# Sliding-window attention: both key blocks of a band folded into one 128-wide row before the exponential, then split again after the transpose

A Trainium2 kernel in raw Bass, reviewed for correctness before it was run.

## The reference

~~~python
import jax, jax.numpy as jnp
from jax import lax
import numpy as np
D_MODEL = 1024
BATCH = 1
SEQ = 2048
DEPTH = 1
CONV_GROUPS = 16
CONV_GROUP_DIM = 64
D_CONV = CONV_GROUPS * CONV_GROUP_DIM
CONV_WIDTH = 3
N_Q_HEADS = 16
N_KV_HEADS = 2
HEAD_DIM = 64
Q_PER_KV = N_Q_HEADS // N_KV_HEADS
D_ATTN = N_Q_HEADS * HEAD_DIM
D_KV = N_KV_HEADS * HEAD_DIM
WINDOW = 128
BLOCK = 128
D_MIX = D_CONV + D_ATTN
D_IN_PROJ = 4 * D_CONV + 2 * D_ATTN + 2 * D_KV
SPLIT_POINTS = (D_CONV, 2 * D_CONV, 3 * D_CONV, 4 * D_CONV,
                4 * D_CONV + D_ATTN,
                4 * D_CONV + D_ATTN + D_KV,
                4 * D_CONV + D_ATTN + 2 * D_KV)
RMS_EPS = 1e-5
kernel_name = "hybrid_shortconv_swa_sink_alibi_parallel"
def rms_norm(x, gain):
    xf = x.astype(jnp.float32)
    y = xf * lax.rsqrt(jnp.mean(xf * xf, axis=-1, keepdims=True) + RMS_EPS)
    return (y * gain.astype(jnp.float32)).astype(x.dtype)
def alibi_slopes(n_heads):
    return jnp.exp2(-8.0 * jnp.arange(1, n_heads + 1, dtype=jnp.float32) / n_heads)
def short_conv(u, w):
    k = w[:, None, :].astype(u.dtype)
    return lax.conv_general_dilated(
        u, k, window_strides=(1,), padding=[(CONV_WIDTH - 1, 0)],
        dimension_numbers=("NWC", "WIO", "NWC"), feature_group_count=u.shape[-1])
def sliding_window_attention(q, k, v, sinks):
    bsz, seq, _ = q.shape
    nb = seq // BLOCK
    q = q.reshape(bsz, nb, BLOCK, N_KV_HEADS, Q_PER_KV, HEAD_DIM)
    k = k.reshape(bsz, nb, BLOCK, N_KV_HEADS, HEAD_DIM)
    v = v.reshape(bsz, nb, BLOCK, N_KV_HEADS, HEAD_DIM)
    pad = ((0, 0), (1, 0), (0, 0), (0, 0), (0, 0))
    k_band = jnp.concatenate([jnp.pad(k, pad)[:, :-1], k], axis=2)
    v_band = jnp.concatenate([jnp.pad(v, pad)[:, :-1], v], axis=2)
    scores = jnp.einsum("bnqhgd,bnkhd->bnhgqk", q, k_band).astype(jnp.float32)
    scores = scores * (HEAD_DIM ** -0.5)
    qi = jnp.arange(BLOCK)
    kj = jnp.arange(2 * BLOCK)
    dist = BLOCK + qi[:, None] - kj[None, :]
    key_pos = jnp.arange(nb)[:, None] * BLOCK - BLOCK + kj[None, :]
    valid = ((dist >= 0) & (dist < WINDOW))[None, :, :] & (key_pos >= 0)[:, None, :]
    slopes = alibi_slopes(N_Q_HEADS).reshape(N_KV_HEADS, Q_PER_KV)
    alibi = -slopes[:, :, None, None] * dist.astype(jnp.float32)
    scores = jnp.where(valid[None, :, None, None], scores + alibi[None, None], -jnp.inf)
    sink = sinks.astype(jnp.float32).reshape(N_KV_HEADS, Q_PER_KV)[None, None, :, :, None, None]
    m = jnp.maximum(jnp.max(scores, axis=-1, keepdims=True), sink)
    p = jnp.exp(scores - m)
    denom = jnp.sum(p, axis=-1, keepdims=True) + jnp.exp(sink - m)
    probs = (p / denom).astype(v.dtype)
    out = jnp.einsum("bnhgqk,bnkhd->bnqhgd", probs, v_band)
    return out.reshape(bsz, seq, D_ATTN)
def setup_inputs(seed: int = 0) -> dict:
    key = jax.random.key(seed)
    ks = jax.random.split(key, 10)
    f32 = jnp.float32
    x = jax.random.normal(ks[0], (BATCH, SEQ, D_MODEL), f32)
    norm_in = 1.0 + 0.1 * jax.random.normal(ks[1], (DEPTH, D_MODEL), f32)
    w_in = jax.random.normal(ks[2], (DEPTH, D_MODEL, D_IN_PROJ), f32) * D_MODEL ** -0.5
    conv_w = jax.random.normal(ks[3], (DEPTH, CONV_WIDTH, D_CONV), f32) * CONV_WIDTH ** -0.5
    attn_sinks = jax.random.normal(ks[4], (DEPTH, N_Q_HEADS), f32)
    norm_conv_out = 1.0 + 0.1 * jax.random.normal(ks[5], (DEPTH, D_CONV), f32)
    norm_attn_out = 1.0 + 0.1 * jax.random.normal(ks[6], (DEPTH, D_ATTN), f32)
    w_out = jax.random.normal(ks[7], (DEPTH, D_MIX, D_MODEL), f32) * D_MIX ** -0.5
    norm_final = 1.0 + 0.1 * jax.random.normal(ks[8], (D_MODEL,), f32)
    return {"x": x, "norm_in": norm_in, "w_in": w_in, "conv_w": conv_w,
            "attn_sinks": attn_sinks, "norm_conv_out": norm_conv_out,
            "norm_attn_out": norm_attn_out, "w_out": w_out, "norm_final": norm_final}
def reference(x, norm_in, w_in, conv_w, attn_sinks, norm_conv_out, norm_attn_out, w_out, norm_final):
    for layer in range(DEPTH):
        h = rms_norm(x, norm_in[layer])
        proj = jnp.einsum("bsd,de->bse", h, w_in[layer])
        cb, cc, cu, gate_c, q, k, v, gate_a = jnp.split(proj, SPLIT_POINTS, axis=-1)
        conv_y = cb * short_conv(cc * cu, conv_w[layer])
        conv_y = rms_norm(conv_y, norm_conv_out[layer]) * jax.nn.silu(gate_c)
        attn_y = sliding_window_attention(q, k, v, attn_sinks[layer])
        attn_y = rms_norm(attn_y, norm_attn_out[layer]) * jax.nn.silu(gate_a)
        mixed = jnp.concatenate([conv_y, attn_y], axis=-1)
        x = x + jnp.einsum("bse,ed->bsd", mixed, w_out[layer])
    return rms_norm(x, norm_final)
_drawn_inputs = setup_inputs
def setup_inputs(seed=0):
    import zlib
    import numpy as np
    out = dict(_drawn_inputs(seed))
    spreads = {}
    factors = {}
    for name, (base, spread) in spreads.items():
        noise = np.random.default_rng([zlib.crc32(name.encode()), seed]).standard_normal(out[name].shape)
        drawn = base * np.exp(spread * noise) if base else spread * noise
        out[name] = __import__('jax').numpy.asarray(drawn.astype(out[name].dtype))
    for name, factor in factors.items():
        out[name] = (out[name] * factor).astype(out[name].dtype)
    return out
~~~

## The kernel before

This version passed the check below.

Parts that the change does not touch are left out, as marked.

~~~python
from contextlib import ExitStack
import concourse.bass as bass
from concourse import mybir
F32 = mybir.dt.float32
F32R = mybir.dt.float32r
I32 = mybir.dt.int32
ALU = mybir.AluOpType
ACT = mybir.ActivationFunctionType
P = 128
SEQ, D_MODEL = 2048, 1024
KT = D_MODEL // P
HEADS, KV_HEADS, HD = 16, 2, 64
TILES = D_MODEL // P
PER_KV = TILES // KV_HEADS
BLOCK = 128
HALVES = 2
HALF = SEQ // HALVES
CHUNK = 512
CHUNKS = HALF // CHUNK
HBLK = HALF // BLOCK
UNIT_BLK = 2
UNITS = HBLK // UNIT_BLK
XT = HALF // P
TT = SEQ // P
MIX_KT = 2 * TILES
EPS = 1e-5
MASKED = -1e30
QSCALE = HD ** -0.5
Q, C, U, B, GC, GA = range(6)
TILE_JOBS = 6
HALF_TILES = 2 + TILE_JOBS * TILES
AHEAD = 2
LOAD_AHEAD = 3
RING = 3
HALF_JOBS = HALF_TILES * CHUNKS
KV_JOBS = 2 * CHUNKS
ITER_JOBS = TILE_JOBS * CHUNKS
JOB_ORDER = [(Q, 0), (Q, 1), (C, 0), (C, 1), (U, 0), (U, 1),
             (B, 0), (GC, 0), (GA, 0), (B, 1), (GC, 1), (GA, 1)]
KV_ORDER = [(0, 0), (1, 0), (0, 1), (1, 1)]
X_AFTER = [(GA, 0), (B, 1), (GC, 1)]
SQUARE_STEPS = 4 * CHUNKS
VECTOR_STEPS = 17
NEWTON = 5
WO_RAW = 3
WO_EARLY = 8
GROUP_KT = 4
# ... lines 48 to 63 left out
BANK_USE = bank_uses()
X_IN_KV = [[(4, 5), (6, 7), (), ()], [(5, 6), (7,), (), ()]]
STAT_GROUPS = [(0, 1), (1, 1), (2, 2), (4, 4)]
def build(nc, x, norm_in, w_in, conv_w, sinks, gain_conv, gain_attn, w_out, norm_final, out):
    ctx, ctx_a, ctx_b = ExitStack(), ExitStack(), ExitStack()
    NH = D_MODEL // CHUNK
    with ctx:
        def sem(name):
            return ctx.enter_context(nc.semaphore(name))
        def sems(name, n):
            return [sem(f"{name}{i}") for i in range(n)]
        def sb(name, shape, dt=F32):
            return ctx_a.enter_context(nc.sbuf_tensor(name, shape, dt))
        def sb_b(name, shape, dt=F32):
            return ctx_b.enter_context(nc.sbuf_tensor(name, shape, dt))
        def pb(name, shape):
            return ctx.enter_context(nc.psum_tensor(name, shape, F32))
        mixed_dram = nc.dram_tensor("mixed", [TT, P, MIX_KT, P], F32, kind="Internal").ap()
        ident = ctx.enter_context(nc.sbuf_tensor("ident", [P, P], F32))
        ones = ctx.enter_context(nc.sbuf_tensor("ones", [P, 1], F32))
        mix_ssq = ctx.enter_context(nc.sbuf_tensor("mix_ssq", [P, 2, TT], F32))
        mix_root = ctx.enter_context(nc.sbuf_tensor("mix_root", [P, 2, TT], F32))
        mix_r = ctx.enter_context(nc.sbuf_tensor("mix_r", [P, 2, TT], F32))
        z_stat = ctx.enter_context(nc.sbuf_tensor("z_stat", [P, 2, 4], F32))
        x_sb = sb("x_sb", [P, 2, D_MODEL])
        gain_in = sb("gain_in", [P, D_MODEL])
        hT_hi = sb("hT_hi", [P, KT, HALF], F32R)
        hT_lo = sb("hT_lo", [P, KT, HALF], F32R)
        w_raw = sb("w_raw", [P, RING, KT, P])
        w_hi = sb("w_hi", [P, RING, KT, P], F32R)
        w_lo = sb("w_lo", [P, RING, KT, P], F32R)
        c_sb = sb("c_sb", [P, CHUNKS, CHUNK])
# ... lines 96 to 107 left out
        ssq_conv = sb("ssq_conv", [P, CHUNKS, CHUNK])
        ssq_attn = sb("ssq_attn", [P, CHUNKS, CHUNK])
        bias = sb("bias", [P, 2, 2, 2 * BLOCK])
        probs = sb("probs", [P, 2, 2, UNIT_BLK, 2 * BLOCK])
        pT_hi = sb("pT_hi", [P, UNIT_BLK, 4 * BLOCK], F32R)
        pT_lo = sb("pT_lo", [P, UNIT_BLK, 4 * BLOCK], F32R)
        o_shift = sb("o_shift", [P, UNIT_BLK, BLOCK])
        smax = sb("smax", [P, 2, 6, 4])
        sink_bc = sb("sink_bc", [P, HEADS])
        sink_now = sb("sink_now", [P, 2, UNIT_BLK])
        conv_sb = sb("conv_sb", [P, TILES, 3])
        gains = sb("gains", [P, 2, TILES])
        x_first = [x_sb[:, 0, :], x_sb[:, 1, :]] + [b[:].rearrange("p a b -> p (a b)") for b in (conv_y, gated, c_sb)] + [
            probs[:, i].rearrange("p h b k -> p (h b k)") for i in range(2)] + [
            cu[:, 0:D_MODEL]]
        vT = tanh_sb
        dist = w_raw[:, 2, 0:2, :].bitcast(I32)
        ROWMAX, MAX, NEGMAX, SINKDIFF, ROWSUM, SINKEXP = range(6)
        job_bank = [pb(f"job_bank{i}", [P, CHUNK]) for i in range(RING)]
        score_bank = [pb(f"score_bank{i}", [P, UNIT_BLK, 2 * BLOCK]) for i in range(2)]
        turn_bank = [pb(f"turn_bank{i}", [P, 4 * BLOCK]) for i in range(2)]
        out_bank = pb("out_bank", [P, UNIT_BLK, 2, BLOCK])
        x_bank = [score_bank[0][:].rearrange("p a b -> p (a b)"), score_bank[1][:].rearrange("p a b -> p (a b)"),
                  turn_bank[0][:], turn_bank[1][:]]
        ctx_a.close()
        wo_raw = sb_b("wo_raw", [P, WO_RAW, D_MODEL])
# ... lines 134 to 140 left out
        gain_final = sb_b("gain_final", [P, D_MODEL])
        ctx.callback(ctx_b.close)
        def wo_part(kt, part):
            return wo_early[:, kt, part, :] if kt < WO_EARLY else wo_late[:, kt - WO_EARLY, part, :]
# ... lines 145 to 183 left out
        v_turned = sem("v_turned")
        v_hi_ready = sem("v_hi_ready")
        v_ready = sem("v_ready")
        q_hi_ready = sem("q_hi_ready")
        scores_done = sem("scores_done")
        scores_read = sem("scores_read")
        unit_begun = sem("unit_begun")
        max_ready = sem("max_ready")
        exp_done = sem("exp_done")
        rinv_ready = sem("rinv_ready")
        probs_ready = sem("probs_ready")
        probs_turned = sem("probs_turned")
        pT_hi_ready = sem("pT_hi_ready")
        pT_ready = sem("pT_ready")
        pv_done = sem("pv_done")
        shifted = sem("shifted")
        attn_ready = sem("attn_ready")
        tanh_ready = sem("tanh_ready")
        gated_ready = sem("gated_ready")
        stored = sems("stored", CHUNKS)
        squares_step = sem("squares_step")
        dve_step = sem("dve_step")
        mix_summed = sem("mix_summed")
        mix_read = sem("mix_read")
        def job_no(hf, it, j, ch):
# ... lines 209 to 223 left out
        def landed_count(hf, it, j):
            return 16 * ((hf * HALF_TILES + 2 + j) // RING + 1) + 16 * (TILE_JOBS // RING) * it
        def unit_no(hf, it, u):
            return hf * UNITS * TILES + u + UNITS * it
        def squares_count(hf, it):
# ... lines 229 to 253 left out
        def _(sp):
# ... lines 255 to 270 left out
            load_first_x(0)
            sp.dma_start(gain_in[:], norm_in.to_broadcast([P, D_MODEL])).then_inc(gain_landed, 16)
            load_first_x(1)
            load_first_x(2)
# ... lines 275 to 277 left out
            for t in range(4, XT):
                load_first_x(t)
            sp.dma_start(sink_bc[:], sinks.to_broadcast([P, HEADS])).then_inc(consts_landed, 16)
            sp.dma_start(conv_sb[:], conv_w).then_inc(consts_landed, 16)
            sp.dma_start(gains[:, 0, :], gain_conv).then_inc(consts_landed, 16)
# ... lines 283 to 285 left out
            for hf in range(HALVES):
                for n in range(LOAD_AHEAD, 2 + LOAD_AHEAD):
                    load_w(hf * HALF_TILES + n)
                def tile(it, g, i4):
# ... lines 290 to 310 left out
                    for k in range(2 * CHUNKS):
# ... lines 312 to 319 left out
                        if last and hf == 1 and k == 0:
                            for ch in range(CHUNKS):
                                sp.wait_ge(stored[ch], 16 * (2 * TILES + 1))
                            load_mix(0, 0)
                            sp.wait_ge(scores_done, unit_no(HALVES, 0, 0))
                            load_mix(1, 1)
                    if last and hf == 0:
# ... lines 327 to 339 left out
            for kt in range(WO_RAW, MIX_KT):
                load_wo(kt)
                if kt == WO_EARLY:
                    for ch in range(CHUNKS):
                        sp.wait_ge(stored[ch], 16 * (2 * HALVES * TILES + 1))
                    sp.wait_ge(mix_summed, HALVES)
                    load_residual(0, 0)
                    load_residual(1, 1)
                    sp.dma_start(gain_final[:], norm_final.to_broadcast([P, D_MODEL])).then_inc(gain_landed, 16)
            with sp.Fori(1, TT // 2) as t2:
                for p in range(2):
                    sp.wait_ge(mix_ready, 2 * t2 + p - 1)
                    load_mix(p, 2 * t2 + p)
                    sp.wait_ge(y_stored[p], 16 * t2)
                    load_residual(p, 2 * t2 + p)
        @block.gpsimd
        def _(pool):
            nc.gpsimd.memset(ident[:], 0.0).then_inc(pool_set, 1)
            nc.gpsimd.memset(ones[:], 1.0)
            nc.gpsimd.memset(cu_halo[:], 0.0)
            nc.gpsimd.memset(keys[:, :, :, 0:BLOCK].bitcast(F32), 0.0)
            nc.gpsimd.memset(vals[:, 0, :, :, :].bitcast(F32), 0.0)
            nc.gpsimd.iota(dist, pattern=[[-1, 2 * BLOCK]], base=BLOCK, channel_multiplier=1)
            pool.wait_ge(pool_set, 1)
            nc.gpsimd.affine_select(out=ident[:], in_=ident[:], compare_op=ALU.not_equal, fill=1.0, base=0,
                                    pattern=[[-1, P]], channel_multiplier=1).then_inc(pool_set, 1)
            pool.wait_ge(bias_set, 1)
            nc.gpsimd.affine_select(out=bias[:], in_=bias[:], compare_op=ALU.is_ge, fill=MASKED, base=BLOCK,
                                    pattern=[[0, 2], [0, 2], [-1, 2 * BLOCK]], channel_multiplier=1
                                    ).then_inc(bias_set, 1)
            pool.wait_ge(bias_set, 2)
            nc.gpsimd.affine_select(out=bias[:], in_=bias[:], compare_op=ALU.is_ge, fill=MASKED, base=-1,
                                    pattern=[[0, 2], [0, 2], [1, 2 * BLOCK]], channel_multiplier=-1
                                    ).then_inc(bias_set, 1)
            pool.wait_ge(bias_set, 3)
            nc.gpsimd.affine_select(out=bias[:, 1], in_=bias[:, 1], compare_op=ALU.is_ge, fill=MASKED,
                                    base=-BLOCK, pattern=[[0, 2], [1, 2 * BLOCK]], channel_multiplier=0
                                    ).then_inc(bias_set, 1)
            for hf in range(HALVES):
                if hf > 0:
                    pool.wait_ge(mix_summed, hf)
                nc.gpsimd.memset(ssq_conv[:], 0.0)
                nc.gpsimd.memset(ssq_attn[:], 0.0).then_inc(squares_step, 1)
                def tile(it, g, i4):
                    def normalise(u):
                        pool.wait_ge(rinv_ready, unit_no(hf, it, u) + 1)
                        nc.gpsimd.tensor_tensor(
                            probs[:, u % 2].rearrange("p h b k -> p (h b) k"),
                            probs[:, u % 2].rearrange("p h b k -> p (h b) k"),
                            smax[:, u % 2, ROWSUM, :].unsqueeze(2).to_broadcast([P, 4, 2 * BLOCK]),
                            ALU.mult).then_inc(probs_ready, 1)
                    def add_squares(src, total, ch, k):
                        pool.wait_ge(squares_step, squares_count(hf, it) + 2 * k)
                        nc.gpsimd.tensor_tensor(square[:], src[:, ch, :], src[:, ch, :],
                                                ALU.mult).then_inc(squares_step, 1)
                        pool.wait_ge(squares_step, squares_count(hf, it) + 2 * k + 1)
                        nc.gpsimd.tensor_tensor(total[:, ch, :], total[:, ch, :], square[:],
                                                ALU.add).then_inc(squares_step, 1)
                    normalise(0)
                    normalise(1)
                    normalise(2)
                    pool.wait_ge(evacuated[job_slot(hf, it, B, 0)], evac_count(hf, it, B, 0))
                    add_squares(conv_y, ssq_conv, 0, 0)
                    normalise(3)
                    pool.wait_ge(attn_ready, unit_no(hf, it, 1) + 2)
                    add_squares(attn_y, ssq_attn, 0, 1)
                    pool.wait_ge(evacuated[job_slot(hf, it, B, 1)], evac_count(hf, it, B, 1))
                    add_squares(conv_y, ssq_conv, 1, 2)
                    pool.wait_ge(attn_ready, unit_no(hf, it, 3) + 2)
                    add_squares(attn_y, ssq_attn, 1, 3)
                tiles_of_half(pool, tile)
# ... lines 411 to 417 left out
        def _(act):
            def split_w(slot, landed, used):
                act.wait_ge(w_landed[slot], landed)
                if used is not None:
                    act.wait_ge(job_done, used)
                nc.scalar.activation(w_hi[:, slot], w_raw[:, slot], ACT.Copy).then_inc(w_hi_ready, 1)
            def square_x(n, source, junk):
                nc.scalar.activation(junk, source, ACT.Square, accum_out=x_stat[:, n % XT, 0:1]
                                     ).then_inc(x_squared, 1)
            def h_hi(hf, t):
                n = hf * XT + t
                for c in range(2):
                    act.wait_ge(x_turned, 2 * n + c + 1)
                    nc.scalar.activation(hT_hi[:, 4 * c:4 * c + 4, t * P:(t + 1) * P],
                                         x_turn_bank(hf, t, c).rearrange("p (k c) -> p k c", c=P),
                                         ACT.Copy).then_inc(h_hi_ready, 1)
            def k_hi(hf, ch):
                slot = BANK_USE["kv", hf, 0, ch] % RING
# ... lines 436 to 445 left out
            def v_copy(hf, ch):
                slot = BANK_USE["kv", hf, 1, ch] % RING
                act.wait_ge(job_done, kv_job_no(hf, 1, ch) + 1)
                nc.scalar.activation(vT[:, ch, :], job_bank[slot][:], ACT.Copy).then_inc(evacuated[slot], 1)
            def split_w_static(n, used=None):
                split_w(n % RING, 16 * (n // RING + 1), used)
            def round_mix(p, t, wait):
                act.wait_ge(mix_landed[p], 8 * (t - p) + 16)
                if wait:
                    act.wait_ge(tile_done, t - 1)
                nc.scalar.activation(mix_hi[:, p], mix_raw[:, p], ACT.Copy).then_inc(mix_hi_ready, 1)
            def round_wo(kt):
                act.wait_ge(wo_landed[kt % WO_RAW], 16 * (kt // WO_RAW + 1))
                nc.scalar.activation(wo_part(kt, 0), wo_raw[:, kt % WO_RAW, :], ACT.Copy).then_inc(wo_hi_ready, 1)
            junk = attn_y[:].rearrange("p a b -> p (a b)")
            for hf in range(HALVES):
# ... lines 462 to 501 left out
                for ch in range(CHUNKS):
                    act.wait_ge(v_turned, hf * CHUNKS + ch + 1)
                    nc.scalar.activation(vals[:, 1 + 4 * ch:5 + 4 * ch, :, 0, :],
                                         turn_bank[ch][:].rearrange("p (b g d) -> p b g d", g=KV_HEADS, d=HD),
                                         ACT.Copy).then_inc(v_hi_ready, 1)
                def tile(it, g, i4):
                    last = isinstance(it, int)
# ... lines 509 to 516 left out
                    def q_hi(ch):
                        act.wait_ge(job_done, job_no(hf, it, Q, ch) + 1)
                        bank = job_bank[job_slot(hf, it, Q, ch)]
                        cols = slice(ch * CHUNK, (ch + 1) * CHUNK)
                        nc.scalar.activation(qs[0:HD, 0, cols], bank[0:HD, :], ACT.Copy, scale=QSCALE)
                        nc.scalar.activation(qs[HD:P, 1, cols], bank[HD:P, :], ACT.Copy, scale=QSCALE
                                             ).then_inc(q_hi_ready, 1)
                    def copy_c(ch):
                        act.wait_ge(job_done, job_no(hf, it, C, ch) + 1)
                        slot = job_slot(hf, it, C, ch)
                        nc.scalar.activation(c_sb[:, ch, :], job_bank[slot][:], ACT.Copy).then_inc(evacuated[slot], 1)
                    def exps(u):
                        act.wait_ge(max_ready, unit_no(hf, it, u) + 1)
                        for c in range(4):
                            nc.scalar.activation(probs[:, u % 2, c // 2, c % 2, :],
                                                 probs[:, u % 2, c // 2, c % 2, :], ACT.Exp,
                                                 bias=smax[:, u % 2, NEGMAX, c:c + 1],
                                                 accum_out=smax[:, u % 2, ROWSUM, c:c + 1])
                        nc.scalar.activation(smax[:, u % 2, SINKEXP, :], smax[:, u % 2, SINKDIFF, :],
                                             ACT.Exp).then_inc(exp_done, 1)
                    def pT_round(u):
                        act.wait_ge(pv_done, unit_no(hf, it, u) + 1)
                        act.wait_ge(probs_turned, unit_no(hf, it, u) + 3)
                        for b in range(UNIT_BLK):
                            nc.scalar.activation(pT_hi[:, b, :], turn_bank[b][:], ACT.Copy).then_inc(pT_hi_ready, 1)
                    def shift(u):
                        act.wait_ge(attn_ready, unit_no(hf, it, u) + 1)
                        act.wait_ge(pv_done, unit_no(hf, it, u) + 2)
                        nc.scalar.activation(o_shift[0:HD], out_bank[HD:P, :, 0, :], ACT.Copy)
                        nc.scalar.activation(o_shift[HD:P], out_bank[0:HD, :, 1, :], ACT.Copy).then_inc(shifted, 1)
                    def tanh_gate(j, ch):
                        if j == GC:
                            act.wait_ge(evacuated[job_slot(hf, it, B, ch)], evac_count(hf, it, B, ch))
                        else:
                            act.wait_ge(gated_ready, gated_count(hf, it, 2 * ch))
                        act.wait_ge(job_done, job_no(hf, it, j, ch) + 1)
                        nc.scalar.activation(tanh_sb[:, ch, :], job_bank[job_slot(hf, it, j, ch)][:], ACT.Tanh,
# ... lines 554 to 631 left out
        def _(dve):
# ... lines 633 to 637 left out
            def split_w(n, slot):
                dve.wait_ge(w_hi_ready, n + 1)
                nc.vector.tensor_tensor(w_lo[:, slot], w_raw[:, slot], w_hi[:, slot].bitcast(F32),
                                        ALU.subtract).then_inc(w_ready, 1)
            def newton(step, r, root, var):
                step(nc.vector.reciprocal(r, root))
# ... lines 644 to 647 left out
            def variance(t, n, count):
                dve.wait_ge(x_squared, n)
                nc.vector.tensor_scalar(x_stat[:, t:t + count, 1:2], x_stat[:, t:t + count, 0:1],
                                        1.0 / D_MODEL, EPS, ALU.mult, ALU.add).then_inc(x_var, 1)
            def x_root(t, n, count):
                dve.wait_ge(x_rooted, n)
                newton(link, *(x_stat[:, t:t + count, i:i + 1] for i in (3, 2, 1)))
            def scale_x(hf, t):
# ... lines 656 to 658 left out
                nc.vector.scalar_tensor_tensor(out=tokens, in0=tokens, scalar=x_stat[:, t, 3:4], in1=gain_in[:],
                                               op0=ALU.mult, op1=ALU.mult).then_inc(x_scaled, 1)
            def h_lo(hf, t):
                n = hf * XT + t
# ... lines 663 to 689 left out
            def wo_rest(kt):
                dve.wait_ge(wo_hi_ready, kt + 1)
                nc.vector.tensor_tensor(wo_part(kt, 1), wo_raw[:, kt % WO_RAW, :], wo_part(kt, 0).bitcast(F32),
                                        ALU.subtract).then_inc(wo_ready, 1)
            dve.sem_inc(scores_read, 1)
            dve.sem_inc(pT_ready, 2)
# ... lines 696 to 699 left out
            for hf in range(HALVES):
# ... lines 701 to 738 left out
                else:
                    dve.wait_ge(pv_done, unit_no(hf, 0, 0) + 1)
                    nc.vector.tensor_copy(keys[:, :, :, 0:BLOCK], keys[:, :, :, HBLK * BLOCK:].bitcast(F32))
                    nc.vector.tensor_copy(vals[:, 0], vals[:, HBLK].bitcast(F32)).then_inc(k_ready, 1)
# ... lines 743 to 753 left out
                for ch in range(CHUNKS):
                    dve.wait_ge(v_hi_ready, hf * CHUNKS + ch + 1)
                    nc.vector.tensor_tensor(vals[:, 1 + 4 * ch:5 + 4 * ch, :, 1, :],
                                            turn_bank[ch][:].rearrange("p (b g d) -> p b g d", g=KV_HEADS, d=HD),
                                            vals[:, 1 + 4 * ch:5 + 4 * ch, :, 0, :].bitcast(F32),
                                            ALU.subtract).then_inc(v_ready, 1)
                if hf > 0:
                    dve.wait_ge(mix_summed, hf)
# ... lines 762 to 764 left out
                def tile(it, g, i4):
                    last = isinstance(it, int)
                    base = steps[0]
                    k = [0]
                    def step(ins):
                        k[0] += 1
                        ins.then_inc(dve_step, 1)
                        dve.wait_ge(dve_step, base + k[0] + VECTOR_STEPS * i4)
                    def split_next(j):
                        if not (last and hf == HALVES - 1 and j + AHEAD >= TILE_JOBS):
                            split_w(tile_no(hf, it, j + AHEAD), tile_slot(hf, j + AHEAD))
                    def q_lo(ch):
# ... lines 777 to 780 left out
                        nc.vector.scalar_tensor_tensor(out=qs[HD:P, 0, cols], in0=bank[0:HD, :], scalar=QSCALE,
                                                       in1=qs[0:HD, 0, cols].bitcast(F32),
                                                       op0=ALU.mult, op1=ALU.subtract)
                        nc.vector.scalar_tensor_tensor(out=qs[0:HD, 1, cols], in0=bank[HD:P, :], scalar=QSCALE,
                                                       in1=qs[HD:P, 1, cols].bitcast(F32),
                                                       op0=ALU.mult, op1=ALU.subtract).then_inc(evacuated[slot], 1)
                    def maxima(u):
                        dve.wait_ge(bias_set, 4)
                        dve.wait_ge(scores_done, unit_no(hf, it, u) + 1)
                        dve.wait_ge(probs_turned, unit_no(hf, it, u) + 1)
                        dve.sem_inc(unit_begun, 1)
                        st = smax[:, u % 2]
                        for c in range(4):
                            h, b = c // 2, c % 2
                            first = 1 if (hf == 0 and u == 0 and b == 0) else 0
                            ins = nc.vector.tensor_tensor_reduce(
                                probs[:, u % 2, h, b, :], score_bank[h][:, b, :], bias[:, first, h, :], 1.0,
                                MASKED, ALU.add, ALU.max, st[:, ROWMAX, c:c + 1])
                        ins.then_inc(scores_read, 1)
                        dve.wait_ge(scores_read, unit_no(hf, it, u) + 2)
                        step(nc.vector.tensor_tensor(st[:, MAX, :], st[:, ROWMAX, :],
                                                     sink_now[:].rearrange("p h b -> p (h b)"), ALU.max))
                        nc.vector.tensor_scalar(st[:, NEGMAX, :], st[:, MAX, :], -1.0, None, ALU.mult)
                        nc.vector.tensor_tensor(st[:, SINKDIFF, :], sink_now[:].rearrange("p h b -> p (h b)"),
                                                st[:, MAX, :], ALU.subtract).then_inc(max_ready, 1)
                    def denominators(u):
                        st = smax[:, u % 2]
                        dve.wait_ge(exp_done, unit_no(hf, it, u) + 1)
                        step(nc.vector.tensor_tensor(st[:, SINKEXP, :], st[:, SINKEXP, :], st[:, ROWSUM, :],
                                                     ALU.add))
                        nc.vector.reciprocal(st[:, ROWSUM, :], st[:, SINKEXP, :]).then_inc(rinv_ready, 1)
                    def pT_rest(u):
                        for b in range(UNIT_BLK):
                            dve.wait_ge(pT_hi_ready, 2 * unit_no(hf, it, u) + b + 1)
                            nc.vector.tensor_tensor(pT_lo[:, b, :], turn_bank[b][:], pT_hi[:, b, :].bitcast(F32),
                                                    ALU.subtract).then_inc(pT_ready, 1)
                    def attn_out(u):
                        dve.wait_ge(shifted, unit_no(hf, it, u) + 1)
                        dve.wait_ge(squares_step, squares_count(hf, it))
                        ch, o = u // 2, (u % 2) * UNIT_BLK * BLOCK
                        cols = slice(o, o + UNIT_BLK * BLOCK)
                        for h in range(2):
                            rows = slice(HD * h, HD * h + HD)
                            ins = nc.vector.tensor_tensor(
                                attn_y[rows, ch, cols].rearrange("p (b q) -> p b q", q=BLOCK),
                                out_bank[rows, :, h, :], o_shift[rows], ALU.add)
                        ins.then_inc(attn_ready, 1)
                    def convolve(ch):
# ... lines 829 to 832 left out
                        nc.vector.tensor_tensor(cu[:, 2 + o:2 + o + CHUNK], job_bank[slot][:], c_sb[:, ch, :],
                                                ALU.mult).then_inc(evacuated[slot], 1)
                        dve.wait_ge(evacuated[slot], evac_count(hf, it, U, ch))
                        step(nc.vector.tensor_scalar(taps[:], cu[:, o:o + CHUNK], conv_sb[:, it, 0:1], None,
                                                     ALU.mult))
                        for d in (1, 2):
                            step(nc.vector.scalar_tensor_tensor(out=taps[:], in0=cu[:, o + d:o + d + CHUNK],
                                                                scalar=conv_sb[:, it, d:d + 1], in1=taps[:],
                                                                op0=ALU.mult, op1=ALU.add))
                    def times_b(ch):
                        slot = job_slot(hf, it, B, ch)
                        dve.wait_ge(job_done, job_no(hf, it, B, ch) + 1)
                        dve.wait_ge(squares_step, squares_count(hf, it))
                        nc.vector.tensor_tensor(conv_y[:, ch, :], job_bank[slot][:], taps[:], ALU.mult
                                                ).then_inc(evacuated[slot], 1)
                        dve.wait_ge(evacuated[slot], evac_count(hf, it, B, ch))
                    def gate(j, ch):
                        slot = job_slot(hf, it, j, ch)
                        dve.wait_ge(tanh_ready, 2 * CHUNKS * (hf * TILES + it) + 2 * ch + (j - GC) + 1)
                        nc.vector.scalar_tensor_tensor(out=tanh_sb[:, ch, :], in0=tanh_sb[:, ch, :], scalar=1.0,
                                                       in1=job_bank[slot][:], op0=ALU.add, op1=ALU.mult
                                                       ).then_inc(evacuated[slot], 1)
                        dve.wait_ge(evacuated[slot], evac_count(hf, it, j, ch))
                    def apply_gate(y, branch, ch):
                        dve.wait_ge(stored[ch], 16 * (2 * (hf * TILES + it) + branch + 1))
                        nc.vector.scalar_tensor_tensor(out=gated[:, ch, :], in0=y[:, ch, :],
                                                       scalar=gains[:, branch, bass.ds(it, 1)],
                                                       in1=tanh_sb[:, ch, :], op0=ALU.mult, op1=ALU.mult
                                                       ).then_inc(gated_ready, 1)
                    ahead = last and hf == 0
                    nc.vector.tensor_scalar(sink_now[:], sink_bc[:, bass.ds(2 * it, 2)].unsqueeze(2).to_broadcast(
                        [P, 2, UNIT_BLK]), 1.0, None, ALU.mult)
                    step(nc.vector.tensor_scalar(cu[:, 0:2], cu_halo[:, it, :], 1.0, None, ALU.mult))
# ... lines 866 to 905 left out
                    attn_out(1)
                    dve.wait_ge(attn_ready, unit_no(hf, it, 1) + 2)
                    apply_gate(attn_y, 1, 0)
                    pT_rest(2)
# ... lines 910 to 932 left out
                    attn_out(3)
                    dve.wait_ge(attn_ready, unit_no(hf, it, 3) + 2)
                    apply_gate(attn_y, 1, 1)
                    step(nc.vector.tensor_scalar(bias[:], bias[:], 0.5, None, ALU.mult))
# ... lines 937 to 952 left out
            def finish(p, t):
# ... lines 954 to 981 left out
                nc.vector.tensor_scalar(z_stat[:, p, 1:2], z_stat[:, p, 0:1], 1.0 / D_MODEL, EPS,
                                        ALU.mult, ALU.add).then_inc(z_var, 1)
                dve.wait_ge(z_rooted, t + 1)
                newton(step, z_stat[:, p, 3:4], z_stat[:, p, 2:3], z_stat[:, p, 1:2])
# ... lines 986 to 994 left out
        def _(pe):
# ... lines 996 to 1005 left out
            def turn_x(hf, t):
# ... lines 1007 to 1009 left out
                for c in range(2):
# ... lines 1011 to 1013 left out
                    elif hf == 1 and t == len(X_AFTER):
                        pe.wait_ge(scores_read, unit_no(hf, 0, 0) + 1)
                    elif hf == 1 and t == len(X_AFTER) + 1:
                        pe.wait_ge(pT_ready, 2 * unit_no(hf, 0, 0) + 2)
                    elif t >= 2:
                        pe.wait_ge(h_ready, h_count(hf, t - 2))
# ... lines 1020 to 1031 left out
            def sum_squares(half):
                pe.wait_ge(squares_step, squares_count(half, TILES))
                pe.wait_ge(attn_ready, unit_no(half + 1, 0, 0) + 1)
                for s, ssq in enumerate((ssq_conv, ssq_attn)):
                    for t in range(XT):
# ... lines 1037 to 1040 left out
            for hf in range(HALVES):
# ... lines 1042 to 1052 left out
                for ch in range(CHUNKS):
                    use = BANK_USE["kv", hf, 1, ch]
                    pe.wait_ge(evacuated[use % RING], use // RING + 1)
                    pe.wait_ge(pT_ready, 2 * unit_no(hf, 0, 0) + 2)
                    for b in range(CHUNK // BLOCK):
                        ins = nc.tensor.transpose(turn_bank[ch][:, b * P:(b + 1) * P],
                                                  vT[:, ch, b * BLOCK:(b + 1) * BLOCK], ident[:])
                    ins.then_inc(v_turned, 1)
                def tile(it, g, i4):
# ... lines 1062 to 1068 left out
                    def scores(u):
                        pe.wait_ge(k_ready, CHUNKS * (hf + 1) + hf)
                        pe.wait_ge(v_ready, CHUNKS * (hf + 1))
                        pe.wait_ge(evacuated[job_slot(hf, it, Q, u // 2)], evac_count(hf, it, Q, u // 2))
                        pe.wait_ge(scores_read, unit_no(hf, it, u) + 1)
                        for h in range(2):
                            for b in range(UNIT_BLK):
                                blk = UNIT_BLK * u + b
                                for part in range(2):
                                    ins = nc.tensor.matmul(
                                        score_bank[h][:, b, :], qs[:, h, blk * BLOCK:(blk + 1) * BLOCK],
                                        keys[:, g, part, blk * BLOCK:(blk + 2) * BLOCK],
                                        start=(part == 0), stop=(part == 1))
                        ins.then_inc(scores_done, 1)
                    def turn(u):
                        pe.wait_ge(probs_ready, unit_no(hf, it, u) + 1)
                        pe.wait_ge(pT_ready, 2 * unit_no(hf, it, u) + 2)
                        for b in range(UNIT_BLK):
                            for kb in range(2):
                                for h in range(2):
                                    o = (2 * kb + h) * BLOCK
                                    ins = nc.tensor.transpose(
                                        turn_bank[b][:, o:o + BLOCK],
                                        probs[:, u % 2, h, b, kb * BLOCK:(kb + 1) * BLOCK], ident[:])
                        ins.then_inc(probs_turned, 1)
                    def weigh(u):
                        pe.wait_ge(pT_ready, 2 * unit_no(hf, it, u) + 4)
                        pe.wait_ge(attn_ready, unit_no(hf, it, u) + 1)
                        if u == 0 and hf > 0:
                            pe.wait_ge(mix_read, hf)
                        for b in range(UNIT_BLK):
                            n = 0
                            for kb in range(2):
                                for pT in (pT_hi, pT_lo):
                                    ins = nc.tensor.matmul(
                                        out_bank[:, b, :, :].rearrange("p h q -> p (h q)"),
                                        vals[:, UNIT_BLK * u + b + kb, g, :, :].rearrange("p s d -> p (s d)"),
                                        pT[:, b, 2 * kb * BLOCK:2 * (kb + 1) * BLOCK],
                                        start=(n == 0), stop=(n == 3))
                                    n += 1
# ... lines 1109 to 1152 left out
            def first_pair():
                for slot in range(RING):
                    uses = BANK_USE["last", HALVES - 1, ITER_JOBS - 1] + 1
                    pe.wait_ge(evacuated[slot], (uses - 1 - slot) // RING + 1)
                pe.wait_ge(scores_read, unit_no(HALVES, 0, 0) + 1)
                for g in range(MIX_KT // GROUP_KT + 1):
                    for p in (1, 0):
# ... lines 1160 to 1163 left out
                        if (p, g) == (1, 1):
                            pe.wait_ge(pT_ready, 2 * unit_no(HALVES, 0, 0) + 2)
                        for kt in range(GROUP_KT * (g - p), GROUP_KT * (g - p + 1)):
                            if p == 0:
# ... lines 1168 to 1186 left out
def kernel(x, norm_in, w_in, conv_w, attn_sinks, norm_conv_out, norm_attn_out, w_out, norm_final):
# ... lines 1188 to 1208 left out
    args = [nc.dram_tensor(n, list(a.shape), F32, kind="ExternalInput").ap() for n, a in arrays.items()]
    out = nc.dram_tensor("out", [SEQ, D_MODEL], F32, kind="ExternalOutput").ap()
# ... lines 1211 to 1214 left out
~~~

## The change

The window is as wide as a block, so for each query and each key column exactly one of the previous and current key blocks is inside the window. The change takes the maximum of the two masked score halves, so the exponential, the normalisation and the PE transposes run on 128 columns instead of 256. After the transpose, the Vector engine multiplies by two triangular 0/1 masks held in `in_block`. This spreads the probabilities back over the two key blocks, in the `probs` storage that the transposes have just freed. The hi/lo rounding and the weighing matmuls then proceed with the same `pT_hi`/`pT_lo` layout as before.

~~~diff
--- before.py
+++ after.py
@@ -79,8 +79,9 @@
         def pb(name, shape):
             return ctx.enter_context(nc.psum_tensor(name, shape, F32))
         mixed_dram = nc.dram_tensor("mixed", [TT, P, MIX_KT, P], F32, kind="Internal").ap()
         ident = ctx.enter_context(nc.sbuf_tensor("ident", [P, P], F32))
+        in_block = ctx.enter_context(nc.sbuf_tensor("in_block", [P, 2, BLOCK], F32))
         ones = ctx.enter_context(nc.sbuf_tensor("ones", [P, 1], F32))
         mix_ssq = ctx.enter_context(nc.sbuf_tensor("mix_ssq", [P, 2, TT], F32))
         mix_root = ctx.enter_context(nc.sbuf_tensor("mix_root", [P, 2, TT], F32))
         mix_r = ctx.enter_context(nc.sbuf_tensor("mix_r", [P, 2, TT], F32))
@@ -116,8 +117,10 @@
         sink_bc = sb("sink_bc", [P, HEADS])
         sink_now = sb("sink_now", [P, 2, UNIT_BLK])
         conv_sb = sb("conv_sb", [P, TILES, 3])
         gains = sb("gains", [P, 2, TILES])
+        parted = probs[:].rearrange("p u h b k -> p u (h b k)").rearrange(
+            "p u (b k h q) -> p u b k h q", b=UNIT_BLK, k=2, h=2)
         x_first = [x_sb[:, 0, :], x_sb[:, 1, :]] + [b[:].rearrange("p a b -> p (a b)") for b in (conv_y, gated, c_sb)] + [
             probs[:, i].rearrange("p h b k -> p (h b k)") for i in range(2)] + [
             cu[:, 0:D_MODEL]]
         vT = tanh_sb
@@ -192,8 +195,9 @@
         exp_done = sem("exp_done")
         rinv_ready = sem("rinv_ready")
         probs_ready = sem("probs_ready")
         probs_turned = sem("probs_turned")
+        masked = sem("masked")
         pT_hi_ready = sem("pT_hi_ready")
         pT_ready = sem("pT_ready")
         pv_done = sem("pv_done")
         shifted = sem("shifted")
@@ -353,8 +357,9 @@
                     sp.wait_ge(y_stored[p], 16 * t2)
                     load_residual(p, 2 * t2 + p)
         @block.gpsimd
         def _(pool):
+            nc.gpsimd.memset(in_block[:], 1.0)
             nc.gpsimd.memset(ident[:], 0.0).then_inc(pool_set, 1)
             nc.gpsimd.memset(ones[:], 1.0)
             nc.gpsimd.memset(cu_halo[:], 0.0)
             nc.gpsimd.memset(keys[:, :, :, 0:BLOCK].bitcast(F32), 0.0)
@@ -362,8 +367,12 @@
             nc.gpsimd.iota(dist, pattern=[[-1, 2 * BLOCK]], base=BLOCK, channel_multiplier=1)
             pool.wait_ge(pool_set, 1)
             nc.gpsimd.affine_select(out=ident[:], in_=ident[:], compare_op=ALU.not_equal, fill=1.0, base=0,
                                     pattern=[[-1, P]], channel_multiplier=1).then_inc(pool_set, 1)
+            nc.gpsimd.affine_select(out=in_block[:, 0], in_=in_block[:, 0], compare_op=ALU.is_ge, fill=0.0, base=-1,
+                                    pattern=[[-1, BLOCK]], channel_multiplier=1)
+            nc.gpsimd.affine_select(out=in_block[:, 1], in_=in_block[:, 1], compare_op=ALU.is_ge, fill=0.0, base=0,
+                                    pattern=[[1, BLOCK]], channel_multiplier=-1)
             pool.wait_ge(bias_set, 1)
             nc.gpsimd.affine_select(out=bias[:], in_=bias[:], compare_op=ALU.is_ge, fill=MASKED, base=BLOCK,
                                     pattern=[[0, 2], [0, 2], [-1, 2 * BLOCK]], channel_multiplier=1
                                     ).then_inc(bias_set, 1)
@@ -382,12 +391,11 @@
                 nc.gpsimd.memset(ssq_attn[:], 0.0).then_inc(squares_step, 1)
                 def tile(it, g, i4):
                     def normalise(u):
                         pool.wait_ge(rinv_ready, unit_no(hf, it, u) + 1)
+                        merged = probs[:, u % 2].rearrange("p h b k -> p (h b) k")[:, :, 0:BLOCK]
                         nc.gpsimd.tensor_tensor(
-                            probs[:, u % 2].rearrange("p h b k -> p (h b) k"),
-                            probs[:, u % 2].rearrange("p h b k -> p (h b) k"),
-                            smax[:, u % 2, ROWSUM, :].unsqueeze(2).to_broadcast([P, 4, 2 * BLOCK]),
+                            merged, merged, smax[:, u % 2, ROWSUM, :].unsqueeze(2).to_broadcast([P, 4, BLOCK]),
                             ALU.mult).then_inc(probs_ready, 1)
                     def add_squares(src, total, ch, k):
                         pool.wait_ge(squares_step, squares_count(hf, it) + 2 * k)
                         nc.gpsimd.tensor_tensor(square[:], src[:, ch, :], src[:, ch, :],
@@ -527,19 +535,20 @@
                         nc.scalar.activation(c_sb[:, ch, :], job_bank[slot][:], ACT.Copy).then_inc(evacuated[slot], 1)
                     def exps(u):
                         act.wait_ge(max_ready, unit_no(hf, it, u) + 1)
                         for c in range(4):
-                            nc.scalar.activation(probs[:, u % 2, c // 2, c % 2, :],
-                                                 probs[:, u % 2, c // 2, c % 2, :], ACT.Exp,
+                            nc.scalar.activation(probs[:, u % 2, c // 2, c % 2, 0:BLOCK],
+                                                 probs[:, u % 2, c // 2, c % 2, 0:BLOCK], ACT.Exp,
                                                  bias=smax[:, u % 2, NEGMAX, c:c + 1],
                                                  accum_out=smax[:, u % 2, ROWSUM, c:c + 1])
                         nc.scalar.activation(smax[:, u % 2, SINKEXP, :], smax[:, u % 2, SINKDIFF, :],
                                              ACT.Exp).then_inc(exp_done, 1)
                     def pT_round(u):
                         act.wait_ge(pv_done, unit_no(hf, it, u) + 1)
-                        act.wait_ge(probs_turned, unit_no(hf, it, u) + 3)
                         for b in range(UNIT_BLK):
-                            nc.scalar.activation(pT_hi[:, b, :], turn_bank[b][:], ACT.Copy).then_inc(pT_hi_ready, 1)
+                            act.wait_ge(masked, 2 * unit_no(hf, it, u) + b + 1)
+                            nc.scalar.activation(pT_hi[:, b, :], parted[:, u % 2, b].rearrange("p k h q -> p (k h q)"),
+                                                 ACT.Copy).then_inc(pT_hi_ready, 1)
                     def shift(u):
                         act.wait_ge(attn_ready, unit_no(hf, it, u) + 1)
                         act.wait_ge(pv_done, unit_no(hf, it, u) + 2)
                         nc.scalar.activation(o_shift[0:HD], out_bank[HD:P, :, 0, :], ACT.Copy)
@@ -797,8 +806,10 @@
                                 probs[:, u % 2, h, b, :], score_bank[h][:, b, :], bias[:, first, h, :], 1.0,
                                 MASKED, ALU.add, ALU.max, st[:, ROWMAX, c:c + 1])
                         ins.then_inc(scores_read, 1)
                         dve.wait_ge(scores_read, unit_no(hf, it, u) + 2)
+                        nc.vector.tensor_tensor(probs[:, u % 2, :, :, 0:BLOCK], probs[:, u % 2, :, :, 0:BLOCK],
+                                                probs[:, u % 2, :, :, BLOCK:], ALU.max)
                         step(nc.vector.tensor_tensor(st[:, MAX, :], st[:, ROWMAX, :],
                                                      sink_now[:].rearrange("p h b -> p (h b)"), ALU.max))
                         nc.vector.tensor_scalar(st[:, NEGMAX, :], st[:, MAX, :], -1.0, None, ALU.mult)
                         nc.vector.tensor_tensor(st[:, SINKDIFF, :], sink_now[:].rearrange("p h b -> p (h b)"),
@@ -809,12 +820,21 @@
                         step(nc.vector.tensor_tensor(st[:, SINKEXP, :], st[:, SINKEXP, :], st[:, ROWSUM, :],
                                                      ALU.add))
                         nc.vector.reciprocal(st[:, ROWSUM, :], st[:, SINKEXP, :]).then_inc(rinv_ready, 1)
                     def pT_rest(u):
+                        dve.wait_ge(probs_turned, unit_no(hf, it, u) + 3)
+                        for b in range(UNIT_BLK):
+                            turned = turn_bank[u % 2][:, 2 * b * BLOCK:2 * (b + 1) * BLOCK]
+                            for kb in range(2):
+                                ins = nc.vector.tensor_tensor(
+                                    parted[:, u % 2, b, kb], turned.rearrange("p (h q) -> p h q", h=2),
+                                    in_block[:, kb].unsqueeze(1).to_broadcast([P, 2, BLOCK]), ALU.mult)
+                            ins.then_inc(masked, 1)
                         for b in range(UNIT_BLK):
                             dve.wait_ge(pT_hi_ready, 2 * unit_no(hf, it, u) + b + 1)
-                            nc.vector.tensor_tensor(pT_lo[:, b, :], turn_bank[b][:], pT_hi[:, b, :].bitcast(F32),
-                                                    ALU.subtract).then_inc(pT_ready, 1)
+                            nc.vector.tensor_tensor(pT_lo[:, b, :],
+                                                    parted[:, u % 2, b].rearrange("p k h q -> p (k h q)"),
+                                                    pT_hi[:, b, :].bitcast(F32), ALU.subtract).then_inc(pT_ready, 1)
                     def attn_out(u):
                         dve.wait_ge(shifted, unit_no(hf, it, u) + 1)
                         dve.wait_ge(squares_step, squares_count(hf, it))
                         ch, o = u // 2, (u % 2) * UNIT_BLK * BLOCK
@@ -1083,14 +1103,12 @@
                     def turn(u):
                         pe.wait_ge(probs_ready, unit_no(hf, it, u) + 1)
                         pe.wait_ge(pT_ready, 2 * unit_no(hf, it, u) + 2)
                         for b in range(UNIT_BLK):
-                            for kb in range(2):
-                                for h in range(2):
-                                    o = (2 * kb + h) * BLOCK
-                                    ins = nc.tensor.transpose(
-                                        turn_bank[b][:, o:o + BLOCK],
-                                        probs[:, u % 2, h, b, kb * BLOCK:(kb + 1) * BLOCK], ident[:])
+                            for h in range(2):
+                                o = (2 * b + h) * BLOCK
+                                ins = nc.tensor.transpose(turn_bank[u % 2][:, o:o + BLOCK],
+                                                          probs[:, u % 2, h, b, 0:BLOCK], ident[:])
                         ins.then_inc(probs_turned, 1)
                     def weigh(u):
                         pe.wait_ge(pT_ready, 2 * unit_no(hf, it, u) + 4)
                         pe.wait_ge(attn_ready, unit_no(hf, it, u) + 1)
~~~

## The check

The check is the build for the chip, then a run in the instruction-level simulator with its race detector on. The run must end, and the outputs must be finite and agree with the reference within bounds. The ways it can end:

A. it passes
B. a data race: two accesses to the same memory (SBUF, PSUM or DRAM) that nothing orders, a PSUM bank conflict among them
C. a semaphore race: a wait that different increments can meet, or an increment or clear that is not ordered with a wait and can change what the wait sees
D. deadlock or hang: instructions wait on each other for ever, whether the build finds the cycle, the simulator stops, or the run times out
E. NaN or inf turns up in an output or on the way
F. wrong values: finite, but they differ from the reference by more than the check allows
G. a read of memory that was never written or still holds another tile's data, or an access out of bounds
H. the build refuses the kernel: no space, an operand or instruction that the hardware rules do not allow, or a check of the builder such as low-precision accumulation
I. the chip stops the program with an error

## The review, before the run

**Algebra.** Valid keys satisfy `0 <= 128+q-k < 128`, so q < k <= q+128. For column c, the previous block is valid when c > q and the current one when c <= q, so the two are complementary. The invalid half holds about -1e30, and still about -8e27 after seven halvings of `bias`, so `ALU.max` picks the valid score exactly. In block 0, both halves are masked for c > q and the exponential gives 0. `ROWMAX` is still taken over all 256 columns, so the maximum is unchanged.

**Masks.** After the transpose the partition is the key. `base=-1, pattern -1, channel_multiplier=1` keeps p > q for `in_block[:, 0]`. `base=0, pattern 1, channel_multiplier=-1` keeps p <= q for `in_block[:, 1]`. Both are right.

**`in_block` ordering.** Its memset precedes the ident memset that raises `pool_set`, and Pool waits for 1 before the selects. The selects come before the Pool instruction that takes `bias_set` to 4. `maxima` waits for 4 before any `pT_rest`. `pool_set` still ends at 2.

**Layout.** `turn` puts (b, h) at `(2 * b + h) * BLOCK`, and `turned` takes 256 columns per b as (h q). `parted[:, u % 2, b]` is flat (k h q), 512 wide. `weigh` slices `2 * kb * BLOCK`, which matches. `parted` covers 2·2·2·128 = 1024 elements, the size of `probs[:, u % 2]`. The masking op has one PSUM input and one SBUF input.

**Merge in `maxima`.** It follows the wait on `scores_read`, so all four reduces have landed. It precedes the instruction that raises `max_ready`, so ACT sees it. It is not a `step`, so `VECTOR_STEPS` stays right.

**`turn_bank`.** PE writes bank u%2 after `pT_ready >= 2n+2`, when `pT_rest(n-1)` has finished. DVE reads it after `probs_turned >= n+3`, when turn n is done. The x, v and output-phase uses of these banks that are shown wait on `pT_ready`, which now covers the masked reads.

**`masked`.** There are two increments per unit, and ACT waits for 2n+b+1. The increment rides the second `kb` op. DVE's later read of `parted` is ordered through `pT_hi_ready`.

**`probs` reuse.** The masked write to `probs[u % 2]` comes after turn u, when Pool, ACT and PE are finished with it. Its new last readers are ACT's rounding and DVE's subtraction. `maxima(u+2)` still waits only for turn u (`probs_turned >= n+1`), so safety now rests on DVE running `pT_rest(u)` first. For `maxima(0)` and `maxima(1)` of the next tile this holds if DVE keeps tile order. For `maxima(2)` after `pT_rest(0)` and `maxima(3)` after `pT_rest(1)`, the order is in lines left out. `turn(1)` needs `pT_rest(0)` and `maxima(3)` needs `turn(1)`, so `pT_rest(0)` must precede `maxima(3)`. The other two pairs are not proved.

**New cycle risk.** ACT's `pT_round(u)` used to depend on PE alone; now it waits for DVE to reach `pT_rest(u)`. DVE runs `attn_out(1)`, which needs `shift(1)`, and `apply_gate(attn_y, 1, 0)`, which follows the GA tanh, before `pT_rest(2)`. If ACT placed `pT_round(2)` ahead of either, the two engines would block each other. The matching ACT order, `shift(1)` then `pT_round(2)`, is the natural one, since both follow `weigh(1)`. This engine order is the place that deserves least trust.

**Space.** Phase-one tensors, with guessed shapes for the twelve lines left out, come to about 206.5 KiB per partition with the new 1 KiB. The Trainium skill's SBUF page gives about 208 KiB usable: tight, but it fits. `in_block` lies below both phase stacks, so their aliasing is unchanged.

**Numerics.** Multiplying by 1 or 0 is exact, and there are no unwritten reads: the exponential and the transposes touch only the first 128 columns, and all 1024 of `parted` are written before being read.

Chances: A 0.60, B 0.09, C 0.02, D 0.15, E 0.01, F 0.06, G 0.01, H 0.05, I 0.01.

Forecast: A

## The result

The version failed with a data race.

~~~text
RaceCondition: Single-core race (core 0)
WRITE(probs) without proper synchronization with prior op READ(probs) which is DVE instruction #113, but this WRITE is only synchronized with DVE instructions through #112.
Prior Instruction I-2503 : DVE TensorTensor wait:S[pT_hi_ready]>=R[DVE_tmp_2500] out=[dt.float32r@pT_lo_set:[[1024, 128], [1, 512]]] in=[dt.float32@probs_set:[[2048, 128], [1, 512]], dt.float32@pT_hi_set:[[1024, 128], [1, 512]]] op=AluOpType.subtract  update:S[pT_ready]++1
Current Instruction I-2516 : DVE TENSOR_TENSOR_REDUCE_ADD_MAX out=[dt.float32@probs_set:[[2048, 128], [1, 256]], dt.float32@smax_set:[[48, 128], [1, 1]]] in=[dt.float32@score_bank0_set:[[512, 128], [1, 256]], dt.float32@bias_set:[[1024, 128], [1, 256]], -1000000000000000000000000000000, 1] isa_opcode=174 verify=True op_name=TENSOR_TENSOR_REDUCE_ADD_MAX rd1_en=True subdim=0 shape=CustomDveShape.TTSS imm2=0.0 row=1 perf_max=0 stateful=False 
~~~

## The repair

A later version passed the same check. Against the failing version:

~~~diff
--- before.py
+++ after.py
@@ -791,18 +791,19 @@
                                                        in1=qs[0:HD, 0, cols].bitcast(F32),
                                                        op0=ALU.mult, op1=ALU.subtract)
                         nc.vector.scalar_tensor_tensor(out=qs[0:HD, 1, cols], in0=bank[HD:P, :], scalar=QSCALE,
                                                        in1=qs[HD:P, 1, cols].bitcast(F32),
                                                        op0=ALU.mult, op1=ALU.subtract).then_inc(evacuated[slot], 1)
                     def maxima(u):
                         dve.wait_ge(bias_set, 4)
                         dve.wait_ge(scores_done, unit_no(hf, it, u) + 1)
                         dve.wait_ge(probs_turned, unit_no(hf, it, u) + 1)
+                        dve.wait_ge(pT_ready, 2 * unit_no(hf, it, u) + (2 if u == 0 else 0))
                         dve.sem_inc(unit_begun, 1)
                         st = smax[:, u % 2]
                         for c in range(4):
                             h, b = c // 2, c % 2
                             first = 1 if (hf == 0 and u == 0 and b == 0) else 0
                             ins = nc.vector.tensor_tensor_reduce(
                                 probs[:, u % 2, h, b, :], score_bank[h][:, b, :], bias[:, first, h, :], 1.0,
                                 MASKED, ALU.add, ALU.max, st[:, ROWMAX, c:c + 1])
                         ins.then_inc(scores_read, 1)
~~~

## Why

The race is over `probs`, between two instructions of the Vector engine.

Before the change, the last readers of `probs[:, u % 2]` were the PE transposes in `turn(u)`. The next writer of that half is `maxima(u+2)`. Its line `dve.wait_ge(probs_turned, unit_no(hf, it, u) + 1)` waits, for unit n, for the turn of unit n-2, which was enough.

The change lengthens the life of that half. `pT_rest` writes the masked product into `parted`, a view of `probs`. ACT reads it in `pT_round`, and the subtract reads it last: `nc.vector.tensor_tensor(pT_lo[:, b, :], parted[:, u % 2, b]...`. The waits in `maxima` were left as they were.

Take units 0 and 2 of the first tile.

- `pT_ready` starts at 2 (`dve.sem_inc(pT_ready, 2)`), and the two subtracts of `pT_rest(0)` raise it to 4.
- `maxima(2)` waits for `probs_turned >= 3`, which is turn 0. That turn waited only for `pT_ready >= 2`, true from the start. In general turn n covers `pT_rest` of unit n-1, so the chain stops one unit short.
- `scores_done >= 3` brings in `scores(2)`, whose own wait, `scores_read >= 3`, covers `maxima(1)`. `weigh(0)` waits for `pT_ready >= 4`. Through `scores_done` it could carry the order only if it preceded `scores(2)` on PE. The PE order and much of the DVE order, whose own waits could also carry it, are left out; the report shows the order was not carried for the reported pair.

The operands identify the subtract. The write has 256 columns and reads `score_bank0`, so h = 0 and it lies in flat columns 0 to 511 of the half. `parted[..., b]` covers columns 512b to 512b+511, so the overlapping read is the subtract with b = 0, DVE #113.

"Through #112" fits the last masking multiply. That multiply raises `masked`, ACT waits for it before its second rounding, and DVE waits for that rounding through `pT_hi_ready`. No wait covers the subtract after it. The offsets and the numbering rule are not printed, so this part is inferred.

The repair is one line: `dve.wait_ge(pT_ready, 2 * unit_no(hf, it, u) + (2 if u == 0 else 0))`. For u = 1, 2, 3 it asks for 2n. After `pT_rest` of unit n-2 the count is 2 + 2(n-1) = 2n, exactly both subtracts that read the half. The subtract itself makes the increment, so the wait is a real completion order, not a silencing. ACT's reads are covered too, since each subtract waited for its `pT_hi_ready`. The repair has no other change, and the run passed, so the wait neither deadlocks nor leaves another reported fault.

For u = 0 the wait is 2n+2, which also takes in unit n-1. The half itself would need only 2n. The evidence does not settle why the stricter value was used or whether 2n would pass there (not run). Nor does it say which of the pairs was reported; the close instruction numbers suggest two calls near each other in the DVE stream.

## On a chip

Harm on a chip is unlikely but not shown either way. The Trainium skill's VectorE page measures same-engine read-after-write hazards, which one intervening DVE op removes, and gives no measurement of one instruction's write following an earlier instruction's read. Here the order is a read then a write on a strict FIFO queue, with the b = 1 subtract between the reported pair, so probably only the checker objects (not run).

## The review in hindsight

The review found the exact place and then judged it by the wrong rule. It wrote that `maxima(u+2)` "still waits only for turn u (`probs_turned >= n+1`), so safety now rests on DVE running `pT_rest(u)` first."

It assumed that program order on one engine counts as ordering, and so asked only whether the calls came in that order. It left that question to the omitted lines and gave B 0.09. The right order alone did not help: the report has the read first and the write after it, with no wait covering the read.

The code points to the stricter rule: DVE repeatedly waits on its own increments, in `step`, after `attn_out` with `dve.wait_ge(attn_ready, unit_no(hf, it, 1) + 2)`, and at the end of `times_b` on `evacuated[slot]`. Tracing the waits of `maxima` backwards would have shown the gap: `turn(u)` waits for `pT_ready >= 2n+2`, which is `pT_rest` of the previous unit, so that wait does not carry `pT_rest(u)` to `maxima(u+2)`. Within a tile, the order then hung on whatever other waits the omitted lines happened to place between the two calls.

The algebra, the masks, the `turn_bank` handover and the `masked` counts hold in the passing version, which keeps them.

## What to carry to other kernels

When a change writes a later intermediate into a buffer that an earlier stage has released, the buffer gets a new last reader. Go back to the next writer and check that its waits reach that reader, counting values; a wait tied to the old last reader need not. Do this even when reader and writer are on the same engine: the race detector asked for a completed semaphore there, and program order did not satisfy it.
